# A change to a kernel

A Trainium2 kernel in Tile for eight cores. Each change is traced through the code before it is run; then its result is given, and at the end why.

## The inputs

From the reference program:

~~~python
D_MODEL = 1024
BATCH = 1
SEQ = 512
DEPTH = 2
CTX_LEN = 256
GRID_W = 64
FOURIER_WIDTH = D_MODEL // 4
N_FOURIER_HEADS = 4
FOURIER_HEAD_DIM = FOURIER_WIDTH // N_FOURIER_HEADS
V_HEAD_DIM = 64
QK_NOPE_DIM = 64
QK_ROPE_DIM = 32
QK_HEAD_DIM = QK_NOPE_DIM + QK_ROPE_DIM
N_MLA_HEADS = (D_MODEL - FOURIER_WIDTH) // V_HEAD_DIM
MLA_WIDTH = N_MLA_HEADS * V_HEAD_DIM
Q_LORA_RANK = 384
KV_LORA_RANK = 128
MIX_WIDTH = FOURIER_WIDTH + MLA_WIDTH
IN_PROJ_WIDTH = FOURIER_WIDTH + Q_LORA_RANK + KV_LORA_RANK + QK_ROPE_DIM
D_FF = 2816
CONV_WIDTH = 3
ROPE_THETA = 10000.0
NORM_EPS = 1e-6
Q_BLOCK = 128
SOFTMAX_SCALE = QK_HEAD_DIM ** -0.5
N_MOD = 6
kernel_name = "hybrid_fourier_mla_convffn_dit"
_drawn_inputs = setup_float32
def setup_float32(seed: int = 0) -> dict:
    key = jax.random.key(0)
    ks = jax.random.split(key, 24)
    f32 = jnp.float32
    def nrm(k, shape, scale):
        return jax.random.normal(k, shape, f32) * scale
    def gain(k, shape):
        return 1.0 + 0.02 * jax.random.normal(k, shape, f32)
    L, D = DEPTH, D_MODEL
    return {
        "x": jax.random.normal(ks[0], (BATCH, SEQ, D), f32),
        "c": jax.random.normal(ks[1], (BATCH, D), f32),
        "ctx": jax.random.normal(ks[2], (BATCH, CTX_LEN, D), f32),
        "c_ctx": jax.random.normal(ks[3], (D,), f32),
        "w_ada": nrm(ks[4], (L, D, N_MOD * D), 0.5 * D ** -0.5),
        "b_ada": nrm(ks[5], (L, N_MOD * D), 0.02),
        "g_mix": gain(ks[6], (L, D)),
        "w_in": nrm(ks[7], (L, D, IN_PROJ_WIDTH), D ** -0.5),
        "w_fourier": nrm(ks[8], (L, FOURIER_WIDTH, FOURIER_WIDTH), FOURIER_WIDTH ** -0.5),
        "b_fourier": nrm(ks[9], (L, FOURIER_WIDTH), 0.02),
        "g_q_a": gain(ks[10], (L, Q_LORA_RANK)),
        "w_q_b": nrm(ks[11], (L, Q_LORA_RANK, N_MLA_HEADS * QK_HEAD_DIM), Q_LORA_RANK ** -0.5),
        "g_kv_a": gain(ks[12], (L, KV_LORA_RANK)),
        "w_kv_b": nrm(ks[13], (L, KV_LORA_RANK, N_MLA_HEADS * (QK_NOPE_DIM + V_HEAD_DIM)), KV_LORA_RANK ** -0.5),
        "w_out": nrm(ks[14], (L, MIX_WIDTH, D), MIX_WIDTH ** -0.5),
        "g_ffn": gain(ks[15], (L, D)),
        "w_up": nrm(ks[16], (L, D, 2 * D_FF), D ** -0.5),
        "w_dw": nrm(ks[17], (L, CONV_WIDTH, 2 * D_FF), CONV_WIDTH ** -0.5),
        "b_dw": nrm(ks[18], (L, 2 * D_FF), 0.02),
        "w_down": nrm(ks[19], (L, D_FF, D), D_FF ** -0.5),
        "g_final": gain(ks[20], (D,)),
    }
def setup_float32(seed=0):
    import zlib
    import numpy as np
    out = dict(_drawn_inputs(seed))
    spreads = {}
    factors = {'ctx': 4.223,
     'g_mix': 8.0,
     'b_fourier': 8.0,
     'g_q_a': 8.0,
     'g_kv_a': 8.0,
     'g_ffn': 6.201,
     'b_dw': 6.966,
     'g_final': 2.95}
    for name, (base, spread) in spreads.items():
        noise = np.random.default_rng([zlib.crc32(name.encode()), seed]).standard_normal(out[name].shape)
        drawn = base * np.exp(spread * noise) if base else spread * noise
        out[name] = __import__('jax').numpy.asarray(drawn.astype(out[name].dtype))
    for name, factor in factors.items():
        out[name] = (out[name] * factor).astype(out[name].dtype)
    return out
def setup_inputs():
    return {k: jnp.asarray(v).astype(jnp.bfloat16) for k, v in setup_float32(0).items()}
~~~

## The kernel

This version passes the check below.

~~~python
import numpy as np
from concourse import mybir, bass
BF = mybir.dt.bfloat16
F16 = mybir.dt.float16
F32 = mybir.dt.float32
FR = mybir.dt.float32r
ALU = mybir.AluOpType
AF = mybir.ActivationFunctionType
AX = mybir.AxisListType
R8 = ("core_a", "core_b", "hbm")
GROUPS = [list(range(8))]
SCALE = 96.0 ** -0.5
EPS = 1e-6
D = 1024
NL, NC = 64, 32
NT = NL + NC
def input_shard_spec():
    return {
        "x": (None, R8, None),
        "ctx": (None, R8, None),
        "w_ada": (None, None, R8),
        "b_ada": (None, R8),
        "w_down": (None, R8, None),
    }
def _tables():
    def dft(n):
        a = 2 * np.pi * ((np.outer(np.arange(n), np.arange(n))) % n) / n
        return np.cos(a), np.sin(a)
    cl, sl = dft(512)
    cc, sc = dft(256)
    cl, sl, cc, sc = cl / 512 ** 0.5, sl / 512 ** 0.5, cc / 16.0, sc / 16.0
    T = np.zeros((8, NT, 8, 192), np.float32)
    for pid in range(8):
        ol = slice(pid * NL, (pid + 1) * NL)
        oc = slice(pid * NC, (pid + 1) * NC)
        for r in range(8):
            rl = slice(r * NL, (r + 1) * NL)
            rc = slice(r * NC, (r + 1) * NC)
            T[pid, 0:NL, r, 0:64] = cl[rl, ol]
            T[pid, 0:NL, r, 64:128] = sl[rl, ol]
            T[pid, NL:NT, r, 128:160] = cc[rc, oc]
            T[pid, NL:NT, r, 160:192] = sc[rc, oc]
    c64, s64 = dft(64)
    BD = np.zeros((128, 2, 128), np.float32)
    for h in range(2):
        b = slice(h * 64, h * 64 + 64)
        BD[b, 0, b] = c64 / 8
        BD[b, 1, b] = -s64 / 8
    rows = np.repeat(np.arange(8), 64).astype(np.float32)
    cols = np.tile(np.arange(64), 8).astype(np.float32)
    inv = 10000.0 ** (-np.arange(8, dtype=np.float32) / 8)
    ang = np.concatenate([rows[:, None] * inv, cols[:, None] * inv], -1)
    cos, sin = np.cos(ang).T, np.sin(ang).T
    c32 = np.concatenate([cos, cos], 0)
    s32 = np.concatenate([-sin, sin], 0)
    TAB = np.zeros((8, 128, 3, NT), np.float32)
    TAB[:, :, 1, NL:] = 1.0
    for pid in range(8):
        o = slice(pid * NL, (pid + 1) * NL)
        for k in range(4):
            q = slice(k * 32, k * 32 + 32)
            TAB[pid, q, 0, 0:NL] = (c32 if k % 2 == 0 else s32)[:, o]
            TAB[pid, q, 0, NL:] = 1.0 if k % 2 == 0 else 0.0
            TAB[pid, q, 1, 0:NL] = c32[:, o]
            TAB[pid, q, 2, 0:NL] = s32[:, o]
    return T.reshape(8, NT, 8 * 192).astype(np.float16), BD.reshape(128, 256).astype(np.float16), TAB.reshape(8, 128, 3 * NT)
def kernel(tc, ins, outs):
    nc = tc.nc
    out = outs[0]
    T_np, BD_np, TAB_np = _tables()
    T_d = nc.inline_tensor(T_np, name="dft_tab")
    BD_d = nc.inline_tensor(BD_np, name="bd_tab")
    TAB_d = nc.inline_tensor(TAB_np, name="rope_tab")
    ID_d = nc.inline_tensor(np.eye(128, dtype=np.float32), name="ident_tab")
    V, S, P, PE, SY = nc.vector, nc.scalar, nc.gpsimd, nc.tensor, nc.sync
    pid = SY.partition_id()
    from contextlib import ExitStack
    with ExitStack() as es:
        wp = es.enter_context(tc.sbuf_pool(name="wp", bufs=1))
        ap = es.enter_context(tc.sbuf_pool(name="ap", bufs=1))
        db = es.enter_context(tc.sbuf_pool(name="db", bufs=2))
        pbig = es.enter_context(tc.psum_pool(name="pbig", bufs=2))
        psm = es.enter_context(tc.psum_pool(name="psm", bufs=4))
        def big():
            return pbig.tile([128, 1024], F32, name="big")
        def sm(dt=F32, n=512):
            return psm.tile([128, n], dt, name="sm")
        warm = wp.tile([128, 512], BF, name="warm")
        V.memset(warm[:], 0.0)
        dmy = wp.tile([1, 8], F32, name="dmy")
        S.activation(dmy[:], warm[0:1, 0:8], AF.Tanh)
        r2 = lambda a: a.flatten().rearrange("(a p) -> a p", p=128)
        cvec = wp.tile([28, 128], BF, name="cvec")
        vec = wp.tile([52, 128], BF, name="vec")
        S.dma_start(out=cvec[0:8, :], in_=r2(ins["c"][:, :]))
        S.dma_start(out=cvec[8:16, :], in_=ins["c_ctx"][:].rearrange("(a p) -> a p", p=128))
        ident = wp.tile([128, 128], F32, name="ident")
        S.dma_start(out=ident[:], in_=ID_d[:, :])
        S.dma_start(out=cvec[16:28, :], in_=r2(ins["b_ada"][:, :]))
        def gate(dma, prod):
            tc.add_manual_dep(dma.ins, prod.ins.name, mybir.DependencyInfo(mybir.DependencyClass.Sync, mybir.DependencyReason.DATA), reason="load after exchange")
        wada = {}
        xin = wp.tile([NT, 1024], BF, name="xin")
        win = {}
        wq = {}
        wkv = {}
        wf = [wp.tile([128, 2, 256], BF, name=f"wf{l}") for l in range(2)]
        wo = {}
        wu = {}
        wd = {}
        dwr = wp.tile([16, 352], BF, name="dwr")
        T = wp.tile([NT, 8, 192], F16, name="T")
        BD = wp.tile([128, 2, 128], F16, name="BD")
        TAB = wp.tile([128, 3, NT], F32, name="TAB")
        def ld(dst, src, g=None):
            d = SY.dma_start(out=dst, in_=src)
            if g is not None:
                gate(d, g)
        def ld_ada(l, g=None):
            wada[l] = wp.tile([128, 8, 768], BF, name="wada")
            a = ins["w_ada"][l].rearrange("(k p) n -> p k n", p=128)
            for k in range(0, 8, 2):
                ld(wada[l][:, k:k + 2, :], a[:, k:k + 2, :], g)
        def ld_win(l, g=None, ks=(0, 2, 4, 6)):
            if 0 in ks:
                win[l] = wp.tile([128, 8, 800], BF, name="win")
            a = ins["w_in"][l].rearrange("(k p) n -> p k n", p=128)
            for k in ks:
                ld(win[l][:, k:k + 2, :], a[:, k:k + 2, :], g)
        def ld_q(l, g=None):
            wq[l] = wp.tile([128, 3, 1152], BF, name="wq")
            wkv[l] = wp.tile([128, 1536], BF, name=f"wkv{l}")
            a = ins["w_q_b"][l].rearrange("(k p) n -> p k n", p=128)
            for k in range(3):
                ld(wq[l][:, k, :], a[:, k, :], g)
            ld(wkv[l][:], ins["w_kv_b"][l], g)
            ld(wf[l][:], ins["w_fourier"][l].rearrange("(k p) n -> p k n", p=128), g)
        def ld_o(l, g=None):
            wo[l] = wp.tile([128, 8, 1024], BF, name="wo")
            a = ins["w_out"][l].rearrange("(k p) n -> p k n", p=128)
            for k in range(0, 8, 2):
                ld(wo[l][:, k:k + 2, :], a[:, k:k + 2, :], g)
        def ld_ffn(l, g=None):
            wu[l] = wp.tile([128, 8, 2, 352], BF, name="wu")
            wd[l] = wp.tile([128, 3, 1024], BF, name="wd")
            a = ins["w_up"][l].rearrange("(k p) n -> p k n", p=128)
            for gv in range(2):
                for k in range(0, 8, 4):
                    ld(wu[l][:, k:k + 4, gv, :], a[:, k:k + 4, bass.ds(pid * 352 + gv * 2816, 352)], g)
            ld(wd[l][:, 0:2, :], ins["w_down"][l][0:256, :].rearrange("(k p) n -> p k n", p=128), g)
            ld(wd[l][0:96, 2, :], ins["w_down"][l][256:352, :], g)
        def ld_dw(g=None):
            for l in range(2):
                for gv in range(2):
                    ld(dwr[l * 8 + gv * 4:l * 8 + gv * 4 + 3, :], ins["w_dw"][l][:, bass.ds(pid * 352 + gv * 2816, 352)], g)
                    ld(dwr[l * 8 + gv * 4 + 3:l * 8 + gv * 4 + 4, :], ins["b_dw"][l:l + 1, bass.ds(pid * 352 + gv * 2816, 352)], g)
        ld_ada(0)
        SY.dma_start(out=xin[0:NL, :], in_=ins["x"][0])
        SY.dma_start(out=xin[NL:NT, :], in_=ins["ctx"][0])
        S.dma_start(out=vec[0:16, :], in_=r2(ins["g_mix"][:, :]))
        S.dma_start(out=vec[16:22, :], in_=r2(ins["g_q_a"][:, :]))
        S.dma_start(out=vec[22:24, :], in_=r2(ins["g_kv_a"][:, :]))
        S.dma_start(out=vec[24:40, :], in_=r2(ins["g_ffn"][:, :]))
        S.dma_start(out=vec[40:44, :], in_=r2(ins["b_fourier"][:, :]))
        S.dma_start(out=vec[44:52, :], in_=ins["g_final"][:].rearrange("(a p) -> a p", p=128))
        ld_win(0, None, (0, 2, 4))
        identb = wp.tile([128, 128], BF, name="identb")
        V.tensor_copy(identb[:], ident[:])
        identh = wp.tile([128, 128], F16, name="identh")
        V.tensor_copy(identh[:], ident[:])
        onesb = wp.tile([128, 1], BF, name="onesb")
        V.memset(onesb[:], 1.0)
        powm = wp.tile([128, 3], F32, name="powm")
        V.memset(powm[:], -0.5)
        QRl = wp.tile([128, 12, NL], FR, name="QRl")
        QRc = wp.tile([128, 12, NC], FR, name="QRc")
        P.memset(QRl[:].bitcast(F32), 0.0)
        P.memset(QRc[:].bitcast(F32), 0.0)
        WKz = [wp.tile([128, 12, 128], BF, name="WKz")] * 2
        P.memset(WKz[0][:], 0.0)
        vc_ps = sm(BF)
        PE.transpose(vc_ps[:, 0:28], cvec[:], identb[0:28, 0:28])
        vc = wp.tile([128, 80], F32, name="vc")
        V.tensor_copy(vc[:, 0:28], vc_ps[:, 0:28])
        th = wp.tile([128, 16], F32, name="th")
        S.activation(th[:], vc[:, 0:16], AF.Tanh, scale=0.5)
        sc1 = wp.tile([128, 16], F32, name="sc1")
        V.scalar_tensor_tensor(sc1[:], th[:], 1.0, vc[:, 0:16], op0=ALU.add, op1=ALU.mult)
        scT = wp.tile([128, 8, 2], F16, name="scT")
        V.tensor_scalar(scT[:].rearrange("p k j -> p j k"), sc1[:].rearrange("p (j k) -> p j k", j=2), 0.5, None, op0=ALU.mult)
        MOD = []
        def ada(l, mid=None):
            mp = sm()
            for j in range(6):
                for k in range(8):
                    PE.matmul(mp[:, j * 2:j * 2 + 2], wada[l][:, k, j * 128:(j + 1) * 128], scT[:, k, :], start=(k == 0), stop=(k == 7))
            loc = wp.tile([128, 6, 2], F32, name=f"modloc{l}")
            prod = V.tensor_tensor(loc[:], mp[:, 0:12].rearrange("p (j t) -> p j t", t=2), vc[:, 16 + 6 * l:22 + 6 * l].unsqueeze(2).broadcast_to([128, 6, 2]), op=ALU.add)
            mod = wp.tile([128, 8, 12], F32, name=f"mod{l}")
            with tc.collective(replica_groups=GROUPS, shared_outs=[mod[:]], sems=1, stream="mod") as cc:
                inc = cc.remote_dma_broadcast_einops(mod[:], loc[:].rearrange("p a b -> p (a b)"), remote_sem=cc.sems[0], repeat="R p f -> S p R f")
                cc.wait_inc(cc.sems[0], inc, acquire=[mod[:]])
            if mid is not None:
                mid()
            M = mod[:].rearrange("p r (j t) -> p (r j) t", t=2)
            G1 = wp.tile([128, 8, 2], F32, name=f"G1{l}")
            G2 = wp.tile([128, 8, 2], F32, name=f"G2{l}")
            V.scalar_tensor_tensor(G1[:], M[:, 8:16, :], 1.0, vc[:, 28 + 8 * l:36 + 8 * l].unsqueeze(2).broadcast_to([128, 8, 2]), op0=ALU.add, op1=ALU.mult)
            V.scalar_tensor_tensor(G2[:], M[:, 32:40, :], 1.0, vc[:, 52 + 8 * l:60 + 8 * l].unsqueeze(2).broadcast_to([128, 8, 2]), op0=ALU.add, op1=ALU.mult)
            if l == 0:
                ld_win(0, prod, (6,))
                ld(TAB[:], TAB_d[bass.ds(pid, 1)].rearrange("o p (a n) -> p (o a) n", a=3), prod)
                ld_q(0, prod)
                ld(BD[:], BD_d[:, :].rearrange("p (a n) -> p a n", a=2), prod)
                ld(T[:], T_d[bass.ds(pid, 1)].rearrange("o p (a n) -> p (o a) n", a=8), prod)
            MOD.append(dict(G1=G1, G2=G2, SH1=M[:, 0:8, :], GT1=M[:, 16:24, :], SH2=M[:, 24:32, :], GT2=M[:, 40:48, :]))
        xT = ap.tile([128, 8, NL], F32, name="xT")
        cT = ap.tile([128, 8, NC], F32, name="cT")
        for hf in range(2):
            xp = sm(BF)
            for k in range(4):
                PE.transpose(xp[:, k * NT:(k + 1) * NT], xin[:, (hf * 4 + k) * 128:(hf * 4 + k + 1) * 128], identb[0:NT, 0:NT])
            v = xp[:, 0:4 * NT].rearrange("p (k t) -> p k t", k=4)
            V.tensor_copy(xT[:, hf * 4:hf * 4 + 4, :], v[:, :, 0:NL])
            V.tensor_copy(cT[:, hf * 4:hf * 4 + 4, :], v[:, :, NL:NT])
        def kprep(l, g=None):
            krw = wp.tile([128, 8, 2, 4, 32], BF, name="krw")
            w3 = win[l][:]
            for ks in (slice(0, 6), slice(6, 8)) if g is None else (slice(0, 8),):
                nk = ks.stop - ks.start
                b4 = lambda v, n: v.unsqueeze(2).broadcast_to([128, nk, 4, n])
                for o, i in ((krw[:, ks, 0, :, :], b4(w3[:, ks, 768:800], 32)), (krw[:, ks, 1, :, 0:16], b4(w3[:, ks, 784:800], 16)), (krw[:, ks, 1, :, 16:32], b4(w3[:, ks, 768:784], 16))):
                    c = V.tensor_copy(o, i)
                    if g is not None:
                        gate(c, g)
                    elif ks.start:
                        gate(c, pre["hi"])
            return krw
        def wprep(l, krw, g):
            wqr = wp.tile([128, 3, 12, 2, 32], BF, name="wqr")
            src = wq[l][:].rearrange("p k (h e) -> p k h e", h=12)
            cp = lambda o, i: gate(V.tensor_copy(o, i), g)
            for k in range(3):
                cp(wqr[:, k, :, 0, :], src[:, k, :, 64:96])
                cp(wqr[:, k, :, 1, 0:16], src[:, k, :, 80:96])
                cp(wqr[:, k, :, 1, 16:32], src[:, k, :, 64:80])
            kp = sm(BF, 1024)
            wv4 = wkv[l][:].rearrange("p (h e) -> p h e", h=12)
            wkc = wp.tile([128, 6, 128], BF, name="wkc")
            cp(wkc[:].rearrange("p c (a e) -> p (c a) e", a=2), wv4[:, :, 0:64])
            for c in range(6):
                PE.transpose(kp[:, c * 128:(c + 1) * 128], wkc[:, c, :], identb[:])
            wqn = wp.tile([128, 3, 768], BF, name="wqn")
            for k in range(3):
                gate(V.tensor_copy(wqn[:, k, :].rearrange("p (h e) -> p h e", h=12), src[:, k, :, 0:64]), g)
            kv_ = kp[:, 0:768].rearrange("p (c n) -> p c n", c=6)
            z = WKz[l][:].rearrange("p (c two) n -> p c two n", two=2)
            V.tensor_copy(z[0:64, :, 0, :], kv_[0:64])
            V.tensor_copy(z[64:128, :, 1, :], kv_[64:128])
            M12 = wp.tile([128, 2, 2, 256], F16, name="M12")
            for cs in range(2):
                m_ps = sm()
                for k in range(2):
                    PE.matmul(m_ps[:, k * 256:(k + 1) * 256], BD[:, cs, :], wf[l][:, k, :], start=True, stop=True)
                S.copy(M12[:, cs, :, :], m_ps[:].rearrange("p (k n) -> p k n", k=2))
            return dict(wqn=wqn, wqr=wqr, krw=krw, M12=M12, wv=wv4)
        dw = wp.tile([128, 3, 16], F32, name="dw")
        def dwprep():
            d_ps = sm(BF)
            for k, w in ((0, 128), (1, 128), (2, 96)):
                PE.transpose(d_ps[0:w, k * 16:(k + 1) * 16], dwr[:, k * 128:k * 128 + w], identb[0:16, 0:16])
            dv = d_ps[:, 0:48].rearrange("p (k n) -> p k n", k=3)
            V.tensor_copy(dw[:, 0:2, :], dv[:, 0:2, :])
            V.tensor_copy(dw[0:96, 2, :], dv[0:96, 2, :])
            for l in range(2):
                V.tensor_scalar(dw[:, 0:2, l * 8 + 4:l * 8 + 8], dw[:, 0:2, l * 8 + 4:l * 8 + 8], 0.5, None, op0=ALU.mult)
                V.tensor_scalar(dw[0:96, 2, l * 8 + 4:l * 8 + 8], dw[0:96, 2, l * 8 + 4:l * 8 + 8], 0.5, None, op0=ALU.mult)
        def heat(n, g):
            w_ = sm()
            for _ in range(n):
                gate(PE.matmul(w_[:, :], warm[:, 0:128], warm[:], start=True, stop=True), g)
        def rms(parts, first=None, hot=False):
            st = sm()
            o = 0
            for xt, n in parts:
                for hf in range(2):
                    sq = ap.tile([128, 4, n], BF, name=f"sq{n}{hf}")
                    S.activation(sq[:], xt[:, hf * 4:hf * 4 + 4, :], AF.Square)
                    for k in range(4):
                        i_ = PE.matmul(st[o:o + n, 0:1], sq[:, k, :], onesb[:], start=(hf + k == 0), stop=(hf * 4 + k == 7))
                        if first is not None and hf + k == 0:
                            gate(i_, pre[first])
                o += n
            if hot:
                heat(4, i_)
            ms = ap.tile([o, 2], F32, name=f"ms{o}")
            prod = V.tensor_scalar(ms[:, 0:1], st[0:o, 0:1], 1.0 / D, EPS, op0=ALU.mult, op1=ALU.add)
            P.tensor_tensor(ms[:, 1:2], ms[:, 0:1], powm[0:o, 0:1], op=ALU.pow)
            rb = sm()
            i_ = PE.matmul(rb[:, 0:o], ms[:, 1:2].broadcast_to([o, 128]), ident[0:o, 0:o], start=True, stop=True)
            if hot:
                heat(6, i_)
            return rb[:, 0:o], prod
        def xg_tile(n):
            return ap.tile([128, 8, NC], F32, name="xgc") if n == NC else ap.tile([128, 8, NT], F32, name="xg")[:, :, 0:n]
        HALVES = (slice(0, 4), slice(4, 8))
        col = lambda v, ks, t, n: v[:, ks, t].unsqueeze(2).broadcast_to([128, 4, n])
        row = lambda v, n: v.unsqueeze(1).broadcast_to([128, 4, n])
        def gained(xt, n, G, t, first=None, hot=False):
            xg = xg_tile(n)
            for ks in HALVES:
                V.tensor_tensor(xg[:, ks, :], xt[:, ks, :], col(G, ks, t, n), op=ALU.mult)
            rs, prod = rms([(xt, n)], first, hot)
            return xg, rs, prod
        KVL, KVC, FIN = {}, {}, {}
        def hilo(n):
            return [ap.tile([128, 8, NC], F16, name=nm + "c") if n == NC else ap.tile([128, 8, NT], F16, name=nm)[:, :, 0:n] for nm in ("hhi", "hlo")]
        def h_first():
            M = MOD[0]
            xg = pre["xg"]
            hi, lo = hilo(NT)
            for k in range(4, 8):
                for o, n, t in ((0, NL, 0), (NL, NC, 1)):
                    S.activation(xg[:, k, o:o + n], xg[:, k, o:o + n], AF.Identity, scale=M["G1"][:, k, t:t + 1], bias=M["SH1"][:, k, t:t + 1])
            ks = HALVES[0]
            for o, n, t in ((0, NL, 0), (NL, NC, 1)):
                v = xg[:, ks, o:o + n]
                V.tensor_tensor(v, v, col(M["G1"], ks, t, n), op=ALU.mult)
                V.tensor_tensor(v, v, col(M["SH1"], ks, t, n), op=ALU.add)
            for ks in HALVES:
                pre.setdefault("hi", V.tensor_copy(hi[:, ks, :], xg[:, ks, :]))
                prod = V.tensor_tensor(lo[:, ks, :], xg[:, ks, :], hi[:, ks, :], op=ALU.subtract)
            return (hi, lo), prod
        def h_split(l, xt, n, t):
            M = MOD[l]
            hi, lo = hilo(n)
            xg, rs, _ = gained(xt, n, M["G1"], t, None, n == NL)
            for ks in HALVES:
                v = xg[:, ks, :]
                V.tensor_tensor(v, v, row(rs, n), op=ALU.mult)
                V.tensor_tensor(v, v, col(M["SH1"], ks, t, n), op=ALU.add)
                S.copy(hi[:, ks, :], v)
            for ks in HALVES:
                prod = V.tensor_tensor(lo[:, ks, :], xg[:, ks, :], hi[:, ks, :], op=ALU.subtract)
            return (hi, lo), prod
        def proj(dst, wsl, hl, after=None):
            for i, hh in enumerate(hl):
                for k in range(8):
                    i_ = PE.matmul(dst, wsl(k), hh[:, k, :], start=(i == 0 and k == 0), stop=(i == 1 and k == 7))
                    if after is not None and i + k == 0:
                        gate(i_, after)
        def keys(l, W, hl, n, o, tag, outs_, after=None):
            kvp = sm()
            proj(kvp[:, 0:n], lambda k: win[l][:, k, 640:768], hl, after)
            sqk = ap.tile([128, n], BF, name="sqk" + tag)
            S.activation(sqk[:], kvp[:, 0:n], AF.Square)
            rp = sm()
            for j in range(2):
                proj(rp[:, j * n:(1 + j) * n], lambda k: W["krw"][:, k, j, :, :].rearrange("p a b -> p (a b)"), hl)
            st = sm()
            PE.matmul(st[0:n, 0:1], sqk[:], onesb[:], start=True, stop=True)
            ms = ap.tile([n, 2], F32, name="msk" + tag)
            V.tensor_scalar(ms[:, 0:1], st[0:n, 0:1], 1.0 / 128, EPS, op0=ALU.mult, op1=ALU.add)
            P.tensor_tensor(ms[:, 1:2], ms[:, 0:1], powm[0:n, 0:1], op=ALU.pow)
            PE.matmul(st[:, 128:128 + n], ms[:, 1:2].broadcast_to([n, 128]), ident[0:n, 0:n], start=True, stop=True)
            ck = ap.tile([128, n], F32, name="ck" + tag)
            S.activation(ck[:], kvp[:, 0:n], AF.Copy, scale=vc[:, 50 + l:51 + l])
            ta = ap.tile([128, n], F32, name="ta" + tag)
            tb = ap.tile([128, n], F32, name="tb" + tag)
            V.tensor_tensor(ta[:], rp[:, 0:n], TAB[:, 1, o:o + n], op=ALU.mult)
            V.tensor_tensor(tb[:], rp[:, n:2 * n], TAB[:, 2, o:o + n], op=ALU.mult)
            send = []
            b = 0
            for dst, tg, w in outs_:
                kvl = ap.tile([128, 2, w], FR, name="kvl" + tg)
                V.tensor_tensor(kvl[:, 1, :], ta[:, b:b + w], tb[:, b:b + w], op=ALU.add)
                prod = V.tensor_tensor(kvl[:, 0, :], ck[:, b:b + w], st[:, 128 + b:128 + b + w], op=ALU.mult)
                K_ = ap.tile([128, 2, 8, w], FR, name="KV" + tg)
                send.append((kvl, K_))
                dst[l] = K_
                b += w
            return [(kvl[:], K_[:], "R p a t -> S p a R t") for kvl, K_ in send]
        def exchange(send):
            with tc.collective(replica_groups=GROUPS, shared_outs=[d for _, d, _ in send], sems=len(send), stream="kvc" if len(send) == 1 else "kv") as cc:
                incs = [cc.remote_dma_broadcast_einops(d, a, remote_sem=cc.sems[i], repeat=pat) for i, (a, d, pat) in enumerate(send)]
                for i, (a, d, pat) in enumerate(send):
                    cc.wait_inc(cc.sems[i], incs[i], acquire=[d])
        def four_in(l, hl, kk):
            fin_loc = ap.tile([NT, 256], F16, name="finloc")
            fp = sm()
            for k in range(8):
                PE.matmul(fp[0:kk, 0:256], hl[0][:, k, :], win[l][:, k, 0:256], start=(k == 0), stop=(k == 7))
            S.copy(fin_loc[0:kk, :], fp[0:kk, 0:256])
            FIN[l] = ap.tile([NT, 8, 256], F16, name="FIN")
            return [(fin_loc[0:kk], FIN[l][0:kk], "R p f -> S p R f")]
        def queries(l, W, hl, n, parts):
            cqp = sm()
            for c in range(3):
                proj(cqp[:, c * n:(c + 1) * n], lambda k: win[l][:, k, 256 + c * 128:384 + c * 128], hl)
            c3 = cqp[:, 0:3 * n].rearrange("p (c t) -> p c t", c=3)
            cq = ap.tile([128, 3, n], F16, name="cq")
            prod = V.tensor_tensor(cq[:], c3, vc[:, 44 + 3 * l:47 + 3 * l].unsqueeze(2).broadcast_to([128, 3, n]), op=ALU.mult)
            st = sm()
            rqs = []
            for i, (tag, QR, o, w, per) in enumerate(parts):
                sq_ = ap.tile([128, 3, per, w], BF, name="sqq" + tag)
                S.activation(sq_[:], c3[:, :, o:o + w].unsqueeze(2).broadcast_to([128, 3, per, w]), AF.Square)
                rows = per * w
                for c in range(3):
                    PE.matmul(st[0:rows, i:i + 1], sq_[:, c, :, :].rearrange("p a t -> p (a t)"), onesb[:], start=(c == 0), stop=(c == 2))
                ms = ap.tile([128, 2], F32, name="msq" + tag)
                V.tensor_scalar(ms[0:rows, 0:1], st[0:rows, i:i + 1], 1.0 / (384 * SCALE * SCALE), EPS / (SCALE * SCALE), op0=ALU.mult, op1=ALU.add)
                P.tensor_tensor(ms[0:rows, 1:2], ms[0:rows, 0:1], powm[0:rows, 0:1], op=ALU.pow)
                rqs.append(ms)
            qn = ap.tile([128, 6, n], F16, name="qn")
            for hf in range(2):
                qp = sm()
                for i in range(3):
                    g = hf * 3 + i
                    for k in range(3):
                        PE.matmul(qp[:, i * n:(i + 1) * n], W["wqn"][:, k, g * 128:(g + 1) * 128], cq[:, k, :], start=(k == 0), stop=(k == 2))
                S.copy(qn[:, hf * 3:hf * 3 + 3, :], qp[:, 0:3 * n].rearrange("p (c t) -> p c t", c=3))
            for hf in range(2):
                qp = sm()
                for i in range(3):
                    g = hf * 3 + i
                    for k in range(3):
                        PE.matmul(qp[:, i * n:(i + 1) * n], W["wqr"][:, k, 2 * g:2 * g + 2, :, :].rearrange("p h a b -> p (h a b)"), cq[:, k, :], start=(k == 0), stop=(k == 2))
                q3 = qp[:, 0:3 * n].rearrange("p (c t) -> p c t", c=3)
                for tag, QR, o, w, per in parts:
                    qz = QR[:].rearrange("p (c two) t -> p c two t", two=2)
                    for b in range(2):
                        sl = slice(b * 64, b * 64 + 64)
                        V.tensor_tensor(qz[sl, hf * 3:hf * 3 + 3, b, :], q3[sl, :, o:o + w], TAB[sl, 0, o:o + w].unsqueeze(1).broadcast_to([64, 3, w]), op=ALU.mult)
            QA = [ap.tile([128, 12, w], FR, name="QA" + tag) for tag, QR, o, w, per in parts]
            for g in range(3):
                qp = sm()
                for i in range(4):
                    h = g * 4 + i
                    PE.matmul(qp[:, i * n:(i + 1) * n], WKz[l][:, h, :], qn[:, h // 2, :], start=True, stop=True)
                v = qp[:, 0:4 * n].rearrange("p (c t) -> p c t", c=4)
                for qa, (tag, QR, o, w, per) in zip(QA, parts):
                    (S.copy if tag == "l" else V.tensor_copy)(qa[:, g * 4:g * 4 + 4, :], v[:, :, o:o + w])
            return [(qa, p[1], ms) for qa, p, ms in zip(QA, parts, rqs)], prod
        def kv_tok(l):
            kt = ap.tile([128, 6, 128], F16, name="kt")
            kl = KVL[l][:, 0, :, :].bitcast(F32).rearrange("p r t -> p (r t)")
            kc = KVC[l][:, 0, :, :].bitcast(F32).rearrange("p r t -> p (r t)")
            for b0, nb, src in ((0, 4, kl), (4, 2, kc)):
                tp = sm()
                for i in range(nb):
                    PE.transpose(tp[:, i * 128:(i + 1) * 128], src[:, i * 128:(i + 1) * 128], ident[:])
                S.copy(kt[:, b0:b0 + nb, :], tp[:, 0:128 * nb].rearrange("p (b n) -> p b n", n=128))
            return kt
        def attend(l, Q, kt, lat):
            QA, QR, rsq = Q
            n = NL if lat else NC
            per = 2 if lat else 3
            rows = per * n
            o = 0 if lat else NL
            OT = ap.tile([128, 12, n], F16, name="OT" + ("l" if lat else "c"))
            col = 1
            nk = 768 if lat else 256
            ntile = 12 // per
            for t in range(ntile):
                s = big()
                hs = slice(t * per, t * per + per)
                q = QA[:, hs, :].rearrange("p h t -> p (h t)")
                qr = QR[:, hs, :].rearrange("p h t -> p (h t)")
                if lat:
                    PE.matmul(s[0:rows, 0:512], q, KVL[l][:, 0, :, :], start=True, stop=False)
                    PE.matmul(s[0:rows, 0:512], qr, KVL[l][:, 1, :, :], start=False, stop=True)
                    c0 = 512
                else:
                    c0 = 0
                PE.matmul(s[0:rows, c0:c0 + 256], q, KVC[l][:, 0, :, :], start=True, stop=False)
                PE.matmul(s[0:rows, c0:c0 + 256], qr, KVC[l][:, 1, :, :], start=False, stop=True)
                mx = db.tile([128, 1], F32, name="mx")
                V.reduce_max(mx[0:rows, :], s[0:rows, 0:nk], axis=AX.X)
                nm = db.tile([128, 1], F32, name="nm")
                V.tensor_scalar(nm[0:rows, :], mx[0:rows, :], rsq[0:rows, col:col + 1], -1.0, op0=ALU.mult, op1=ALU.mult)
                Pt = db.tile([128, 768], F16, name="Pt")
                sums = db.tile([128, 1], F32, name="sums")
                S.activation(Pt[0:rows, 0:nk], s[0:rows, 0:nk], AF.Exp, bias=nm[0:rows, :], scale=rsq[0:rows, col:col + 1], accum_out=sums[0:rows, :])
                rc = db.tile([128, 1], F32, name="rc")
                V.reciprocal(rc[0:rows, :], sums[0:rows, :])
                dg = db.tile([128, 128], F16, name="dg")
                V.tensor_scalar(dg[0:rows, 0:rows], identh[0:rows, 0:rows], rc[0:rows, :], None, op0=ALU.mult)
                nb = nk // 128
                PT = db.tile([128, 768], F16, name="PT")
                hb = 3 if lat else 2
                for b0 in range(0, nb, hb):
                    tp = sm()
                    for b in range(hb):
                        PE.matmul(tp[:, b * rows:(b + 1) * rows], Pt[0:rows, (b0 + b) * 128:(b0 + b + 1) * 128], dg[0:rows, 0:rows], start=True, stop=True)
                    (V.tensor_copy if (b0 == 0 and (lat or t % 2)) else S.copy)(PT[:, b0 * rows:(b0 + hb) * rows], tp[:, 0:hb * rows])
                op = sm()
                for b in range(nb):
                    PE.matmul(op[:, 0:rows], kt[:, b if lat else b + 4, :], PT[:, b * rows:(b + 1) * rows], start=(b == 0), stop=(b == nb - 1))
                ov = op[:, 0:rows].rearrange("p (h t) -> p h t", h=per)
                if t % 2 == 0:
                    S.copy(OT[:, hs, :], ov)
                else:
                    V.tensor_copy(OT[:, hs, :], ov)
            return OT
        def mix_out(l, W, OT, AB, lat, xt, first=None):
            n = NL if lat else NC
            tag = "l" if lat else "c"
            mix = ap.tile([128, 8, n], F16, name="mix" + tag)
            fo = sm()
            a0, b0 = (0, 64) if lat else (128, 160)
            for m in range(2):
                i = 0
                for cs, c0 in ((0, a0), (1, b0)):
                    for k in range(2):
                        PE.matmul(fo[:, m * n:(m + 1) * n], W["M12"][:, cs, k, m * 128:(m + 1) * 128], AB[:, k, c0:c0 + n], start=(i == 0), stop=(i == 3))
                        i += 1
                S.activation(mix[:, m, :], fo[:, m * n:(m + 1) * n], AF.Identity, bias=vc[:, 68 + 2 * l + m:69 + 2 * l + m])
            for hf in range(2):
                vp = sm()
                for i in range(6):
                    h = hf * 6 + i
                    b = (h % 2) * 64
                    PE.matmul(vp[b:b + 64, (i // 2) * n:(i // 2 + 1) * n], W["wv"][:, h, 64:128], OT[:, h, :], start=True, stop=True)
                (V.tensor_copy if hf == 0 else S.copy)(mix[:, 2 + hf * 3:5 + hf * 3, :], vp[:, 0:3 * n].rearrange("p (c t) -> p c t", c=3))
            gt = MOD[l]["GT1"]
            for hf in range(4):
                yp = sm()
                for mm in range(2):
                    m = hf * 2 + mm
                    for k in range(8):
                        i_ = PE.matmul(yp[:, mm * n:(mm + 1) * n], wo[l][:, k, m * 128:(m + 1) * 128], mix[:, k, :], start=(k == 0), stop=(k == 7))
                        if first is not None and hf + mm + k == 0:
                            gate(i_, pre[first])
                for mm in range(2):
                    m = hf * 2 + mm
                    V.scalar_tensor_tensor(xt[:, m, :], yp[:, mm * n:(mm + 1) * n], gt[:, m, (0 if lat else 1):(1 if lat else 2)], xt[:, m, :], op0=ALU.mult, op1=ALU.add)
        def fourier(l):
            AB = ap.tile([128, 2, 192], F16, name="AB")
            w = 192 if l == 0 else 128
            kk = NT if l == 0 else NL
            ps = sm()
            for m in range(2):
                for r in range(8):
                    PE.matmul(ps[:, m * w:(m + 1) * w], FIN[l][0:kk, r, m * 128:(m + 1) * 128], T[0:kk, r, 0:w], start=(r == 0), stop=(r == 7))
            V.tensor_copy(AB[:, :, 0:w], ps[:, 0:2 * w].rearrange("p (m n) -> p m n", m=2))
            return AB
        def gather_h(l, xt, lat, first=None):
            n = NL if lat else NC
            tag = "l" if lat else "c"
            M = MOD[l]
            t = 0 if lat else 1
            xg, rs, st_ = gained(xt, n, M["G2"], t, first)
            h2 = []
            for hf, ks in enumerate(HALVES):
                h_ = ap.tile([128, 4, n], F16, name=f"h2{tag}{hf}")
                V.tensor_tensor(xg[:, ks, :], xg[:, ks, :], row(rs, n), op=ALU.mult)
                prod = V.tensor_tensor(h_[:], xg[:, ks, :], col(M["SH2"], ks, t, n), op=ALU.add)
                h2.append(h_)
            H = [ap.tile([128, 8, 4, n], F16, name=f"H{tag}{h}") for h in range(2)]
            with tc.collective(replica_groups=GROUPS, shared_outs=[h_[:] for h_ in H], sems=2, stream="h" + tag) as cc:
                for h in range(2):
                    inc = cc.remote_dma_broadcast_einops(H[h][:].rearrange("p r k t -> p r (k t)"), h2[h][:].rearrange("p k t -> p (k t)"), remote_sem=cc.sems[h], repeat="R p f -> S p R f")
                for h in range(2):
                    cc.wait_inc(cc.sems[h], inc, acquire=[H[h][:]])
            if l == 1:
                heat(16, st_)
            return H, prod
        def up(l, H, lat, g):
            n = NL if lat else NC
            N = 8 * n
            for c, w in ((0, 128), (1, 128), (2, 96)):
                ts = []
                for gv in range(2):
                    u = (sm() if lat else big())[0:w, 0:N]
                    for k in range(8):
                        i_ = PE.matmul(u, wu[l][:, k, gv, c * 128:c * 128 + w], H[k // 4][:, :, k % 4, :], start=(k == 0), stop=(k == 7))
                        pre.setdefault(("up", l, lat), i_)
                    pr = lambda i: dw[0:w, c, l * 8 + gv * 4 + i:l * 8 + gv * 4 + i + 1]
                    t_ = db.tile([128, 512], F32, name=f"cv{gv}")
                    o_ = db.tile([128, 512], F16, name=f"co{gv}")
                    S.activation(t_[0:w, 0:N], u, AF.Identity, bias=pr(3), scale=pr(1))
                    V.scalar_tensor_tensor(t_[0:w, 1:N], u[:, 0:N - 1], pr(0), t_[0:w, 1:N], op0=ALU.mult, op1=ALU.add)
                    V.scalar_tensor_tensor(o_[0:w, 0:N - 1], u[:, 1:N], pr(2), t_[0:w, 0:N - 1], op0=ALU.mult, op1=ALU.add)
                    V.tensor_copy(o_[0:w, N - 1:N], t_[0:w, N - 1:N])
                    ts.append(o_)
                th_ = db.tile([128, 512], F16, name="thg")
                S.activation(th_[0:w, 0:N], ts[0][0:w, 0:N], AF.Tanh, scale=0.5)
                V.tensor_scalar(th_[0:w, 0:N], th_[0:w, 0:N], 1.0, None, op0=ALU.add)
                V.tensor_tensor(th_[0:w, 0:N], th_[0:w, 0:N], ts[0][0:w, 0:N], op=ALU.mult)
                V.tensor_tensor(g[0:w, c, :], th_[0:w, 0:N], ts[1][0:w, 0:N], op=ALU.mult)
                yield c
        def down(l, g, lat, xt, between=None):
            n = NL if lat else NC
            N = 8 * n
            tag = "l" if lat else "c"
            gt = MOD[l]["GT2"]
            tt = 0 if lat else 1
            nh = 4 if lat else 2
            per = 8 // nh
            CH = ((0, 128), (1, 128), (2, 96))
            dps = {}
            def part(m, cs):
                for c, w in cs:
                    i_ = PE.matmul(dps[m], wd[l][0:w, c, m * 128:(m + 1) * 128], g[0:w, c, :], start=(c == 0), stop=(c == 2))
                return i_
            def alloc(m):
                if lat:
                    dps[m] = (big() if m in (0, 3, 6) else sm())[:, 0:N]
                elif m % 2 == 0:
                    one = sm()
                    dps[m], dps[m + 1] = one[:, 0:N], one[:, N:2 * N]
            if lat:
                for m in range(4):
                    alloc(m)
                    part(m, CH[0:2])
            after = between() if between is not None else None
            snd = [ap.tile([128, 8 * 2 * NL], F16, name=f"snd{h}")[:].rearrange("p (r k t) -> p r k t", r=8, k=per) for h in range(nh)]
            rcv = [ap.tile([128, 8, per, n], F16, name=f"rcvl{h}" if lat else f"Hc{h}") for h in range(nh)]
            with tc.collective(replica_groups=GROUPS, shared_outs=[r_[:] for r_ in rcv], sems=nh, stream="d" + tag) as cc:
                for h in range(nh):
                    for pair in range(per // 2):
                        m0 = h * per + pair * 2
                        for m in (m0, m0 + 1):
                            if m not in dps:
                                alloc(m)
                        for m in (m0, m0 + 1):
                            i_ = part(m, CH[2:] if lat and m < 4 else CH)
                            if after is not None and m == 0:
                                gate(i_, after)
                        for e in range(2):
                            prod = (V.tensor_copy if e else S.copy)(snd[h][:, :, pair * 2 + e, :], dps[m0 + e].rearrange("p (r t) -> p r t", r=8))
                    inc = cc.remote_dma_broadcast_einops(rcv[h][:].rearrange("p r k t -> p r (k t)"), snd[h][:].rearrange("p r k t -> p r (k t)"), remote_sem=cc.sems[h], rearrange="R p S f -> S p R f")
                for h in range(nh):
                    cc.wait_inc(cc.sems[h], inc, acquire=[rcv[h][:]])
            if l == 1:
                heat(10, prod)
            def finish(hs=range(nh)):
                for h in hs:
                    ps = sm()
                    for r in range(8):
                        i_ = PE.matmul(ps[:, 0:per * n], identh[:], rcv[h][:, r, :, :], start=(r == 0), stop=(r == 7))
                    for mm in range(per):
                        m = h * per + mm
                        V.scalar_tensor_tensor(xt[:, m, :], ps[:, mm * n:(mm + 1) * n], gt[:, m, tt:tt + 1], xt[:, m, :], op0=ALU.mult, op1=ALU.add)
                return i_
            return finish
        pre = {}
        def early():
            vc2_ps = sm(BF)
            PE.transpose(vc2_ps[:, 0:52], vec[:, :], identb[0:52, 0:52])
            V.tensor_copy(vc[:, 28:80], vc2_ps[:, 0:52])
            rs, _ = rms([(xT, NL), (cT, NC)])
            pre["xg"] = xg = xg_tile(NT)
            for xt, o, n in ((xT, 0, NL), (cT, NL, NC)):
                p_ = V.tensor_tensor(xg[:, :, o:o + n], xt[:], rs[:, o:o + n].unsqueeze(1).broadcast_to([128, 8, n]), op=ALU.mult)
            heat(7, p_)
        ada(0, early)
        hl_, prod = h_first()
        krw = kprep(0)
        W = dict(krw=krw)
        exchange(keys(0, W, hl_, NT, 0, "a", [(KVL, "l", NL), (KVC, "c", NC)]) + four_in(0, hl_, NT))
        W = wprep(0, krw, prod)
        (Ql, Qc), prod = queries(0, W, hl_, NT, [("l", QRl, 0, NL, 2), ("c", QRc, NL, NC, 3)])
        ld_o(0, prod)
        ld_ffn(0, prod)
        ld_dw(prod)
        ld_ada(1)
        ld_win(1)
        ld_q(1)
        kt = kv_tok(0)
        OTl = attend(0, Ql, kt, True)
        dwprep()
        AB = fourier(0)
        mix_out(0, W, OTl, AB, True, xT)
        Hl, prod = gather_h(0, xT, True)
        ada(1)
        OTc = attend(0, Qc, kt, False)
        mix_out(0, W, OTc, AB, False, cT)
        W = wprep(1, kprep(1, prod), prod)
        gl = ap.tile([128, 3, 512], F16, name="gl")
        gc = ap.tile([128, 3, 256], F16, name="gc")
        ul = up(0, Hl, True, gl)
        next(ul)
        Hc, prod = gather_h(0, cT, False, ("up", 0, True))
        ld_o(1, prod)
        next(ul)
        for _ in up(0, Hc, False, gc):
            pass
        fin_c = down(0, gc, False, cT)
        next(ul)
        keep = []
        def between():
            i_ = fin_c()
            keep.append(h_split(1, cT, NC, 1)[0])
            return i_
        fin_l = down(0, gl, True, xT, between)
        i_ = fin_l((0, 1, 2))
        exchange(keys(1, W, keep[0], NC, NL, "c", [(KVC, "c", NC)], i_))
        fin_l((3,))
        hl_, _ = h_split(1, xT, NL, 0)
        exchange(keys(1, W, hl_, NL, 0, "l", [(KVL, "l", NL)]) + four_in(1, hl_, NL))
        (Ql,), prod = queries(1, W, hl_, NL, [("l", QRl, 0, NL, 2)])
        ld_ffn(1, prod)
        kt = kv_tok(1)
        OTl = attend(1, Ql, kt, True)
        AB = fourier(1)
        mix_out(1, W, OTl, AB, True, xT)
        Hl, _ = gather_h(1, xT, True)
        for _ in up(1, Hl, True, gl):
            pass
        down(1, gl, True, xT)()
        xg = xg_tile(NL)
        st = sm()
        yp = big()
        for hf, ks in enumerate(HALVES):
            sq = ap.tile([128, 4, NL], BF, name=f"sq{NL}{hf}")
            S.activation(sq[:], xT[:, ks, :], AF.Square)
            V.tensor_tensor(xg[:, ks, :], xT[:, ks, :], vc[:, 72 + 4 * hf:76 + 4 * hf].unsqueeze(2).broadcast_to([128, 4, NL]), op=ALU.mult)
            for k in range(4):
                PE.matmul(st[0:NL, 0:1], sq[:, k, :], onesb[:], start=(hf + k == 0), stop=(hf * 4 + k == 7))
        ms = ap.tile([NL, 2], F32, name="ms64")
        V.tensor_scalar(ms[:, 0:1], st[0:NL, 0:1], 1.0 / D, EPS, op0=ALU.mult, op1=ALU.add)
        P.tensor_tensor(ms[:, 1:2], ms[:, 0:1], powm[0:NL, 0:1], op=ALU.pow)
        for m in range(8):
            PE.transpose(yp[0:NL, m * 128:(m + 1) * 128], xg[:, m, :], ident[:])
        NY = 4
        cy = 1024 // NY
        y = [ap.tile([NL, cy], BF, name=f"y{h}") for h in range(NY)]
        for h in range(NY):
            if h % 2 == 0:
                V.tensor_scalar(y[h][:], yp[0:NL, h * cy:(h + 1) * cy], ms[:, 1:2], None, op0=ALU.mult)
            else:
                S.activation(y[h][:], yp[0:NL, h * cy:(h + 1) * cy], AF.Copy, scale=ms[:, 1:2])
        Y = [wp.tile([NL, 8, cy], BF, name=nm) for nm in ("wo", "win", "wq", "wada")]
        with tc.collective(replica_groups=GROUPS, shared_outs=[v[:] for v in Y], sems=NY, stream="mod") as cc:
            for h in range(NY):
                inc = cc.remote_dma_broadcast_einops(Y[h][:], y[h][:], remote_sem=cc.sems[h], repeat="R p f -> S p R f")
            for h in range(NY):
                cc.wait_inc(cc.sems[h], inc, acquire=[Y[h][:]])
        o3 = out[0].rearrange("(r p) f -> p r f", r=8)
        for h in range(NY):
            (SY if h % 2 == 0 else S).dma_start(out=o3[:, :, h * cy:(h + 1) * cy], in_=Y[h][:])
~~~

## The check

Each version is built for the chip and then run in the instruction-level simulator with its race detector on. The run must end, and the outputs must be finite and agree with the reference within bounds. A version can fail by a data race, a semaphore race, a deadlock, NaN or inf, wrong values, a read of memory that it has not written, or a refusal by the build. The simulator fills memory that was never written with NaN and refuses most reads of bytes that still belong to an earlier tile. Tile gives a tile its slot at its first write; tiles of one tag take their slots in the order in which the code first writes them, while other ready work may be reordered; a deadlock over slots is found when the kernel is built.

## Change 1, to the kernel above

~~~diff
--- before.py
+++ after.py
@@ -685,21 +685,19 @@
         Hc, prod = gather_h(0, cT, False, ("up", 0, True))
         ld_o(1, prod)
         next(ul)
-        for _ in up(0, Hc, False, gc):
-            pass
+        uc = up(0, Hc, False, gc)
+        next(uc)
+        next(uc)
+        next(ul)
+        next(uc)
+        fin_l = down(0, gl, True, xT)
         fin_c = down(0, gc, False, cT)
-        next(ul)
-        keep = []
-        def between():
-            i_ = fin_c()
-            keep.append(h_split(1, cT, NC, 1)[0])
-            return i_
-        fin_l = down(0, gl, True, xT, between)
-        i_ = fin_l((0, 1, 2))
-        exchange(keys(1, W, keep[0], NC, NL, "c", [(KVC, "c", NC)], i_))
-        fin_l((3,))
+        fin_l()
         hl_, _ = h_split(1, xT, NL, 0)
         exchange(keys(1, W, hl_, NL, 0, "l", [(KVL, "l", NL)]) + four_in(1, hl_, NL))
+        fin_c()
+        hc_, _ = h_split(1, cT, NC, 1)
+        exchange(keys(1, W, hc_, NC, NL, "c", [(KVC, "c", NC)]))
         (Ql,), prod = queries(1, W, hl_, NL, [("l", QRl, 0, NL, 2)])
         ld_ffn(1, prod)
         kt = kv_tok(1)
~~~

### Trace

1. The diff has one hunk with these parts.
   - The loop over `up(0, Hc, False, gc)` becomes a held generator `uc`. The order is uc c=0, uc c=1, ul c=2, uc c=2. It touches `big`, `sm` and tags `cv0/1`, `co0/1`, `thg`, `gl`, `gc`.
   - `down(0, gl, True, xT)` now precedes `down(0, gc, False, cT)` and has no `between`. It touches tags `snd0..3`, `rcvl0..3`, `Hc0/1` and streams "dl", "dc".
   - `fin_l()` runs whole, then the latent `h_split`, keys and exchange.
   - `fin_c()`, the context `h_split`, its keys and its exchange move after the latent exchange. The gates `after` and `i_` are gone.

2. Interleaved generators. Does a suspended `up` hold a slot the other needs? Every tile of a trip (`u`, `t_`, `o_`, `th_`) is allocated after the previous `yield c` and last read before the next one, by `V.tensor_tensor(g[0:w, c, :], ...)`. So nothing is live across a yield. Tag `cv0` (2 slots) sees writers ul0, ul1, uc0, uc1, ul2, uc2, each released by its own trip. Trip c=2 has w=96 and writes `g[0:96, 2, :]`, and `part` reads `g[0:w, c, :]` with the same w. `ul` and `uc` each get three `next` calls, so chunks 0, 1 and 2 of both `gl` and `gc` are written before either `down` is traced. None is left unwritten.

3. Inputs of `uc`. `Hc` comes from `gather_h(0, cT, False, ("up", 0, True))`, and its gate key is set by `pre.setdefault` in the first `next(ul)`, which remains above. Each of its two halves is acquired by its `wait_inc`. `wu[0]` is still layer 0, because `ld_ffn(1, prod)` sits after `queries`.

4. PSUM in the latent `down`. `big` is 4096 bytes, two banks, times 2 slots, giving 4 banks. `sm` is 4 banks. Trips m=0..3 take big, sm, sm, big and run `CH[0:2]`, that is c=0 with start and c=1. With `between` None, `after` is None and nothing intervenes. Then h=0 finishes m=0,1 with c=2 and stop, and copies out. At h=1, m=2,3 finish. At h=2, m=4,5 take the other two `sm` slots, and m=6 takes a `big` slot that m=0 gave back. m=7 takes the `sm` slot m=1 gave back. Do the open groups share a bank? Each uses `[:, 0:512]` of its own tile, one bank each, so no `first_mm` of one clears another's bits, the hazard the Trainium skill's PSUM page describes. The latest `big` users before are uc2's two `u` tiles, read by the conv ops earlier in code order; no manual dependency points backwards to hold them.

5. PSUM in the context `down`. N=256, and m=0,1 share an `sm`, columns 0:256 and 256:512. `part(0, CH)` runs all three chunks before `part(1, CH)` starts, so the second start clears bits of a finished group only, leaving its data. The 4 shared tiles are released by the copies to `snd`. This order inside the bank is independent of the `down` swap.

6. Does reversing the two `down` calls break the send buffers? `snd0` is 8·2·64 = 1024 F16 elements. Latent views it as r=8, k=2, t=64, and context as r=8, k=4, t=32, also 1024 fully written elements. Latent uses snd0..snd3, then context rewrites snd0 and snd1. They are new tiles of the tags, so their first writes depend on all accessors of the old tiles, including the broadcast that reads them. That broadcast needs no later context work, so there is no cycle.

7. Receive buffers. Latent receives into `rcvl0..3`. Context receives into `Hc0/Hc1`, the tag names also used by `gather_h`'s `H{tag}{h}`. Shape is [128,8,4,32] both times. The old contents are read by the three `uc` trips, all traced before the context `down`. `shared_outs` names the new tile and covers the peer's release. A closure created earlier does not keep an old tile: `fin_c` reads the new `rcv`, and no later tile of tag `Hc0` or `Hc1` is written in layer 1, since layer 1 has no context FFN. So delaying `fin_c` past the latent exchange is harmless.

8. Semaphores and collective order. Each collective names its own stream and its number of sems: "dl" 4, "dc" 2, "kv" 2, "kvc" 1. The counts per stream are unchanged: dl, kv twice, dc, kvc once. Could cores wait in opposite orders? All eight run the same program, and sends of "dl" precede any wait on it in each core, as do those of "dc". Each `wait_inc` needs sends traced earlier only. Nothing circular appears.

9. Latent chain. `fin_l()` takes h=0..3 with two m each, so all eight `xT[:, m, :]` update before `h_split(1, xT, NL, 0)`. The identity matmuls use one `sm`, 128 columns. `MOD[1]` exists from `ada(1)`, and `W` is layer 1 from `wprep(1, ...)`. `keys` receives `after=None`, which its test permits.

10. Context chain. `fin_c()` updates `cT` m=0..7 by h=0,1. `h_split(1, cT, NC, 1)` uses `hhic`, `hloc`, `xgc`, `sq32*`, `ms32`; the latent path uses `hhi`, `hlo`, `xg`, `sq64*`, `ms64`. So `hl_` survives for `queries`, which reads it after the context exchange. `keys` with tag "c" uses `sqkc`, `ckc`, `tac`, `kvlc`, distinct from "l". Its PSUM needs kvp, rp and st, three of four `sm` slots, with nothing else in code order holding one: the latent `rs` tile and `four_in`'s `fp` are already read.

11. Consumers and names. `KVC[1]` is set by the moved `keys` and acquired by its exchange before `kv_tok(1)` and `attend(1, ...)` read it. Its slot tag `KVc` was last read by layer 0's `attend(0, Qc, ...)`, traced far above. `keep` and `i_` have no later reader in the body. `prod` for `ld_ffn(1, prod)` is taken from `queries`; the `wu`, `wd` slots are last read by the two layer 0 consumers, already traced. No tag or shape is new, so SBUF does not grow.

12. The removed gates were two orderings between PE instructions, `gate(i_, after)`. Their operands have real dependencies tracked by Tile, so no data order rested on them.

13. Weighing. No place led to a failure. The riskiest new access is the context `down` rewriting `snd0`/`snd1` behind the latent broadcast, closed by the new tile's dependency on the old tile's release. The arithmetic is unchanged. The version is forecast to pass, the residual doubt lying in the collectives' unprinted ready signalling.

Verdict before the run: it passes the check (chance of passing: 88 in 100).

### Result

The version passed the check.

## Why change 1 passed

A near version read memory that it had not written, or went out of bounds:

~~~text
concourse.bass_interp.WorkerFailure: Worker process crashed during simulation: 1 (exit code 1), 2 (exit code 1), 3 (exit code 1), 4 (exit code 1), 5 (exit code 1), 6 (exit code 1), 7 (exit code 1), 8 (exit code 1)
Worker 1 raised RuntimeError: Attempt to read data for sbuf tensor gl_1321 (id: 172) accessed memory that's uninitialized
(The other workers' errors are in this exception's `raised`, and on stderr.)
~~~

From that version to this one:

~~~diff
--- before.py
+++ after.py
@@ -685,4 +685,5 @@
         Hc, prod = gather_h(0, cT, False, ("up", 0, True))
         ld_o(1, prod)
+        next(ul)
         uc = up(0, Hc, False, gc)
         next(uc)
~~~

The easiest place to break was the count of `next(ul)`. `up` writes one chunk per resumption, `V.tensor_tensor(g[0:w, c, :], ...)`, and then yields, while `down` reads all three chunks through `CH = ((0, 128), (1, 128), (2, 96))`.

This version resumes `ul` once before `gather_h(0, cT, ...)`, once after `ld_o(1, prod)`, and once between the second and third `next(uc)`. Those trips write chunks 0, 1 and 2 of `gl`, all traced before `down(0, gl, True, xT)`. `gc` gets its three from `uc`.

The near version lacks only the `next(ul)` after `ld_o(1, prod)`. Its `ul` ran twice, so `gl[0:96, 2, :]` had no writer before layer 0's latent `down`; the next write of it is in `up(1, Hl, True, gl)`. `part` with c=2 would still read it, and the message names that tile: `gl_1321 ... uninitialized`. The message does not name the reading instruction; the c=2 matmul of the latent `down` is likely.

The rule comes from the code, a generator body runs only as far as it is resumed, and the message shows the checker refusing the unwritten read. The delayed `fin_c` is safe too: `cT`, `Hc0` and `Hc1` get no conflicting write between the two calls.

On a chip. No chip run of this version is shown, and a pass in the simulator leaves that open.

The trace in hindsight. Step 2 decided it: `ul` and `uc` each "get three `next` calls", which is exactly what the near version lacks.

One false count, in step 8: `"kv" 2`. The layer 0 exchange on that stream sends `KVL`, `KVC` and `FIN`, so `sems=len(send)` is 3; only the layer 1 exchange has 2. The verdict does not rest on it.

Step 7's "covers the peer's release" and step 8's view of cross-core order leaned on builder behaviour that is not printed. The pass settles both for the simulator. `wait_inc` by default executes nothing and holds no engine; this core's later reads and writes of the acquired buffers wait for the count. So the `wait_inc` calls in the two reordered `down` bodies hold up no send by themselves. The doubt in step 13 about ready signals is settled for the simulator likewise.

To carry over. When a loop over a generator is split into hand-placed `next` calls, count the resumptions of each generator before the first consumer against the chunks that the consumer reads.
